# A change to a kernel

A Trainium2 kernel in Tile. Each change is traced through the code before it is run; then its result is given, and at the end why.

## The inputs

From the reference program:

~~~python
D_MODEL = 1024
BATCH = 1
SEQ = 1024
DEPTH = 1
HEAD_DIM = 64
POOL_WIDTH = D_MODEL // 4
POOL_WINDOWS = (2, 4, 8, 16)
POOL_GROUPS = len(POOL_WINDOWS)
POOL_GROUP_DIM = POOL_WIDTH // POOL_GROUPS
ATTN_WIDTH = D_MODEL - POOL_WIDTH
ATTN_HEADS = ATTN_WIDTH // HEAD_DIM
DILATION_CFG = ((128, 1), (512, 4), (2048, 16))
N_DIL = len(DILATION_CFG)
HEADS_PER_DIL = ATTN_HEADS // N_DIL
ATTN_OUT_WIDTH = HEADS_PER_DIL * HEAD_DIM
IN_PROJ_WIDTH = POOL_WIDTH + 3 * ATTN_WIDTH
OUT_PROJ_WIDTH = POOL_WIDTH + ATTN_OUT_WIDTH
ROT_DIM = HEAD_DIM // 4
ROPE_THETA = 500000.0
D_FF = 11 * D_MODEL // 4
CONV_WIDTH = 3
BLOCK = 128
NORM_EPS = 1e-6
N_MOD = 6
kernel_name = "hybrid_pool_dilated_attn_convffn_block"
_drawn_inputs = setup_inputs
def setup_inputs(seed: int = 0) -> dict:
    key = jax.random.key(seed)
    ks = jax.random.split(key, 20)
    f32 = jnp.float32
    nrm = lambda k, shape, s: jax.random.normal(k, shape, f32) * s
    L = DEPTH
    return {
        "x": nrm(ks[0], (BATCH, SEQ, D_MODEL), 1.0),
        "c": nrm(ks[1], (BATCH, D_MODEL), 1.0),
        "positions": jnp.broadcast_to(jnp.arange(SEQ, dtype=jnp.int32), (BATCH, SEQ)),
        "w_ada": nrm(ks[2], (L, D_MODEL, N_MOD * D_MODEL), D_MODEL ** -0.5),
        "b_ada": nrm(ks[3], (L, N_MOD * D_MODEL), 0.02),
        "g_pre_mix": 1.0 + nrm(ks[4], (L, D_MODEL), 0.05),
        "g_post_mix": 1.0 + nrm(ks[5], (L, D_MODEL), 0.05),
        "g_pre_ffn": 1.0 + nrm(ks[6], (L, D_MODEL), 0.05),
        "g_post_ffn": 1.0 + nrm(ks[7], (L, D_MODEL), 0.05),
        "w_in": nrm(ks[8], (L, D_MODEL, IN_PROJ_WIDTH), D_MODEL ** -0.5),
        "w_pool": nrm(ks[9], (L, POOL_GROUPS, POOL_GROUP_DIM, POOL_GROUP_DIM), POOL_GROUP_DIM ** -0.5),
        "b_pool": nrm(ks[10], (L, POOL_GROUPS, POOL_GROUP_DIM), 0.02),
        "pool_scale": 1.0 + nrm(ks[11], (L, POOL_WIDTH), 0.05),
        "w_out": nrm(ks[12], (L, OUT_PROJ_WIDTH, D_MODEL), OUT_PROJ_WIDTH ** -0.5),
        "w_up": nrm(ks[13], (L, D_MODEL, 2 * D_FF), D_MODEL ** -0.5),
        "conv_w": nrm(ks[14], (L, CONV_WIDTH, D_FF), CONV_WIDTH ** -0.5),
        "conv_b": nrm(ks[15], (L, D_FF), 0.02),
        "w_down": nrm(ks[16], (L, D_FF, D_MODEL), D_FF ** -0.5),
    }
def setup_inputs(seed=0):
    import zlib
    import numpy as np
    out = dict(_drawn_inputs(seed))
    spreads = {}
    factors = {'b_pool': 5.37, 'conv_b': 7.711}
    for name, (base, spread) in spreads.items():
        noise = np.random.default_rng([zlib.crc32(name.encode()), seed]).standard_normal(out[name].shape)
        drawn = base * np.exp(spread * noise) if base else spread * noise
        out[name] = __import__('jax').numpy.asarray(drawn.astype(out[name].dtype))
    for name, factor in factors.items():
        out[name] = (out[name] * factor).astype(out[name].dtype)
    return out
~~~

## The kernel

This version passes the check below. Parts that the changes do not touch are left out, as marked.

~~~python
from contextlib import ExitStack
import numpy as np
import concourse.bass as bass
import concourse.tile as tile
from concourse import mybir
from concourse._compat import with_exitstack
F32 = mybir.dt.float32
F32R = mybir.dt.float32r
I32 = mybir.dt.int32
AF = mybir.ActivationFunctionType
ALU = mybir.AluOpType
P = 128
S = 1024
D = 1024
NT = S // P
NK = D // P
DFF = 2816
NC_FF = DFF // P
EPS = 1e-6
NEG = -1e30
HD = 64
# ... lines 22 to 25 left out
def _two_pi_parts():
    rest, parts = 2.0 * np.pi, []
    for _ in range(4):
        e = np.floor(np.log2(rest)) - 7
        c = np.floor(rest / 2.0**e) * 2.0**e
        parts.append(float(c))
        rest -= c
    parts.append(float(np.float32(rest)))
    return parts
COLS = {}
def _layout():
    at = 0
    for name, n in (
        ("g_pre_mix", 8), ("g_post_mix", 8), ("g_pre_ffn", 8), ("g_post_ffn", 8), ("b_ada", 48), ("c", 8),
        ("b_pool", 2), ("pool_scale", 2), ("conv_b", NC_FF), ("conv_w0", NC_FF), ("conv_w1", NC_FF),
        ("conv_w2", NC_FF), ("freq", 8),
# ... lines 42 to 53 left out
NCONST = _const_layout()
LAST_X = (8, 6)
TURN_AT = ((5, 4, 0, 0), (6, 2, 0, 1), (6, 7, 1, 0), (7, 2, 1, 1), (8, 3, 2, 0), (8, 7, 2, 1), (9, 7, 3, 0), (10, 3, 3, 1))
START = "a0 x0 i0 x1 x2 x3 x4 x5 w0 a1 w1 a2 a3 w2 a4 a5 w3 a6 a7 x6 x7 m0"
WARM = (5, 5, 5)
NB = 2
NRM = 6
RT = 3
SPL = 3
MU = 2
LAG_0 = 8
ON_ACT = ((4, 0), (6, 1))
MSPL = 6
# ... lines 67 to 75 stand in the diff
SLOTS = ((2, 3), (4, 5), (0, 1), (6, 7))
LAG_QK, LAG_T, LAG_PV, LAG_AT, LAG_S, LAG_K, GAP = 9, 7, 4, 11, 16, 4, 4
@with_exitstack
def block_kernel(ctx: ExitStack, tc: tile.TileContext, x, pos, cols, rows, consts, w_ada_a, w_ada_b, w_in_u,
# ... lines 80 to 91 stand in the diff
        return PS[:, b, :] if n is None else PS[:, b, :n]
    def copy(eng, o, i):
        if eng is nc.scalar:
            nc.scalar.activation(o, i, AF.Copy)
        else:
            eng.tensor_copy(o, i)
    cst = cp.tile([P, NCONST], F32, name="cst")
    col = cp.tile([P, NCOL], F32, name="col")
    posi = cp.tile([P, NT], I32, name="posi")
    nc.sync.dma_start(col, cols)
    nc.sync.dma_start(posi, pos)
    early = CONST["band"][0]
    def cs(name):
        return cst[:, CONST[name][0]:CONST[name][1]]
    def cl(name, j=None):
        a, b = COLS[name]
        return col[:, a:b] if j is None else col[:, a + j:a + j + 1]
    ident, band, pairs = cs("ident"), cs("band"), cs("pairs")
    one = cp.tile([P, 1], F32, name="one")
    nc.vector.memset(one, 1.0)
    onesr = cp.tile([P, P], F32R, name="onesr")
    nc.vector.tensor_copy(onesr, one.to_broadcast([P, P]))
    ones = onesr.bitcast(F32)
    epst = cp.tile([P, 1], F32, name="epst")
    nc.vector.memset(epst, EPS)
    def root(ssq, n=1, scale=1.0 / D):
        sd = sp.tile([P, n], F32, name="sd", tag="sm_sd")
        nc.scalar.activation(sd, ssq, AF.Sqrt, bias=epst, scale=scale)
        return sd
    def newton(sd, mean, n=1):
        r0 = sp.tile([P, n], F32, name="r0", tag="sm_r0")
        nc.vector.reciprocal(r0, sd)
        v = sp.tile([P, n], F32, name="v", tag="sm_v")
        mean(v)
        for i in range(n):
            c = slice(i, i + 1)
            nc.vector.tensor_scalar(v[:, c], v[:, c], r0[:, c], r0[:, c], op0=ALU.mult, op1=ALU.mult)
        nc.vector.tensor_scalar(v, v, -0.5, 1.5, op0=ALU.mult, op1=ALU.add)
        return r0, v
    def rsqrt_parts(ssq, sd, n=1):
        return newton(sd, lambda v: nc.vector.tensor_scalar(v, ssq, 1.0 / D, EPS, op0=ALU.mult, op1=ALU.add), n)
# ... lines 133 to 135 left out
    def split(raw, wh, wl, hi_eng=None, lo_eng=None):
        copy(hi_eng or nc.scalar, wh, raw)
        (lo_eng or nc.vector).tensor_tensor(wl, raw, wh.bitcast(F32), ALU.subtract)
    def load_raw(src, n):
        raw = rp.tile([P, n], F32, name="raw", tag="raw")
        nc.sync.dma_start(raw, src)
        return raw
    def load_piece(src, n, lo_eng=None):
        raw = load_raw(src, n)
        wh = wp.tile([P, n], F32R, name="wh", tag="wh")
        wl = wp.tile([P, n], F32R, name="wl", tag="wl")
        split(raw, wh, wl, lo_eng=lo_eng)
        return wh, wl
    xv = x.rearrange("(t p) d -> p t d", p=P)
    def wide(name):
        parts = [r2.tile([P, 2, D], F32, name=f"{name}0", tag="r2a"), r2.tile([P, 2, D], F32, name=f"{name}1", tag="r2b"),
                 r2.tile([P, 4, D], F32, name=f"{name}2", tag="r2c")]
# ... lines 153 to 155 left out
    nc.scalar.activation(cact, cl("c"), AF.Silu)
# ... lines 157 to 167 left out
    hh = r1.tile([P, NK, S], F32R, name="hh", tag="ra")
    hl_ = [r1.tile([P, n, S], F32R, name="hl", tag=t) for n, t in ((4, "rb0"), (2, "rb1"), (2, "rb2"))]
# ... lines 170 to 174 left out
    def proj_mm(o, t, ws, k):
        wh, wl = ws[k // 2]
        c0 = (k % 2) * 384
        a, b = hh[:, k, t * P:(t + 1) * P], hl[k][:, t * P:(t + 1) * P]
        nc.tensor.matmul(o, a, wh[:, c0:c0 + 384], start=k == 0, stop=False)
        nc.tensor.matmul(o, a, wl[:, c0:c0 + 384], start=False, stop=False)
        nc.tensor.matmul(o, b, wh[:, c0:c0 + 384], start=False, stop=k == 7)
    NS = 6
    ET = mybir.EngineType
# ... lines 184 to 188 left out
    def angles():
        nc.vector.tensor_copy(posf, posi)
        nc.vector.tensor_tensor(ang, posf[:, :, None].to_broadcast([P, NT, 8]),
                                cl("freq")[:, None, :].to_broadcast([P, NT, 8]), ALU.mult)
        nc.vector.tensor_scalar(turns, ang, INV_2PI, MAGIC, op0=ALU.mult, op1=ALU.add)
        nc.vector.tensor_scalar(turns, turns, MAGIC, None, op0=ALU.subtract)
        for part in _two_pi_parts():
            nc.vector.scalar_tensor_tensor(ang, turns, -part, ang, op0=ALU.mult, op1=ALU.add)
        nc.vector.tensor_scalar(ang, ang, 3.1415925, -3.1415925, op0=ALU.min, op1=ALU.max)
        nc.scalar.activation(sin, ang, AF.Sin)
        nc.scalar.activation(cos, ang, AF.Sin, scale=0.5)
        nc.vector.tensor_mul(cos, cos, cos)
        nc.vector.tensor_scalar(cos, cos, -2.0, 1.0, op0=ALU.mult, op1=ALU.add)
    inner = ExitStack()
    bq = inner.enter_context(tc.tile_pool(name="bq", bufs=1))
    uscr = [None] + [tc.dram_tile([S, 2 * UW], F32, name=f"uscr{g}") for g in (1, 2)]
    vscr = [None] + [tc.dram_tile([S, P], F32, name=f"vscr{g}") for g in (1, 2)]
# ... lines 206 to 212 left out
    def evac(un, t, b):
        m, j = divmod(t, 2)
        if m not in un.qs:
            un.qs[m] = bq.tile([P, 2, 256], F32, name="qs", tag="qs", bufs=2)
        nc.scalar.activation(un.qs[m][:, j], PS[:, b, 0:256], AF.Copy)
        if un.g == 0:
            nc.vector.tensor_copy(un.V[:, t], PS[:, b, 256:384])
            return
        vs = bq.tile([P, P], F32, name="vs", tag="vs", bufs=3)
        nc.vector.tensor_copy(vs, PS[:, b, 256:384])
        if un.g == 1:
            dst = vscr[1].rearrange("(r n i) c -> n i r c", r=4, n=2)[t // 4, 32 * (t % 4):32 * (t % 4) + 32]
        else:
            dst = vscr[2].rearrange("(r i) c -> i r c", r=16)[8 * t:8 * t + 8]
        nc.sync.dma_start(dst, vs)
    def rope(un, m):
        q4 = un.qs[m].rearrange("p t (a d) -> p t a d", d=HD)
        t1, t2 = q4[:, :, :, 0:8], q4[:, :, :, 8:16]
        cb = cos[:, 2 * m:2 * m + 2, None, :].to_broadcast([P, 2, 4, 8])
        sb = sin[:, 2 * m:2 * m + 2, None, :].to_broadcast([P, 2, 4, 8])
        tm = bq.tile([P, 4, 2, 4, 8], F32, name="tm", tag="tm", bufs=2)
        nc.vector.tensor_mul(tm[:, 0], t1, cb)
        nc.vector.tensor_mul(tm[:, 1], t2, sb)
        nc.vector.tensor_mul(tm[:, 2], t2, cb)
        nc.vector.tensor_mul(tm[:, 3], t1, sb)
        nc.vector.tensor_sub(t1, tm[:, 0], tm[:, 1])
        nc.vector.tensor_add(t2, tm[:, 2], tm[:, 3])
    un = Unit(0, None)
    with tc.tile_pool(name="st", bufs=2) as st:
        wa, raws = [], []
        def load(what, i):
            if what == "x":
                nc.sync.dma_start(xt[i], xv[:, i])
            elif what == "i":
                nc.sync.dma_start(cst[:, :early], consts[:, :early])
            elif what == "m":
                nc.sync.dma_start(cst[:, early:], consts[:, early:])
            elif what == "w":
                raws.append(load_raw(w_in_u[0, :, 2 * i:2 * i + 2, :], 768))
            else:
                w = st.tile([P, 8, 256], F32, name="wa", tag="wa", bufs=3)
                nc.sync.dma_start(w, w_ada_a[i])
                wa.append(w)
# ... lines 256 to 261 left out
        def norm_b(t, n=1):
            r0, v = rsqrt_parts(ssq[:, t:t + n], roots[t], n)
            for i in range(n):
                if (t, i) in ON_ACT:
                    nc.vector.tensor_scalar_mul(v[:, i:i + 1], v[:, i:i + 1], r0[:, i:i + 1])
                    nc.scalar.activation(xt[t + i], xt[t + i], AF.Copy, scale=v[:, i:i + 1])
                else:
                    nc.vector.tensor_scalar(xt[t + i], xt[t + i], r0[:, i:i + 1], v[:, i:i + 1], op0=ALU.mult,
                                            op1=ALU.mult)
        def mods(kc, part):
# ... lines 272 to 275 left out
                accs[kc] = st.tile([P, 2, 256], F32, name="acc", tag="acc", bufs=2)
                for i in range(2):
                    nc.vector.tensor_scalar_mul(accs[kc][:, i], w[:, 4 * i], cact[:, 4 * i:4 * i + 1])
            for j in ((1,), (2, 3))[part]:
                for i in range(2):
                    kb = 4 * i + j
# ... lines 282 to 306 left out
        def h_rest(g):
            h32 = st.tile([P, 8, 256], F32, name="wa", tag="wa", bufs=3)[:, 0:4]
            for i in range(4):
                k = 4 * g + i
                nc.scalar.activation(h32[:, i], PS[:, 6 + i // 2, (i % 2) * 256:(i % 2) * 256 + 256], AF.Identity,
                                     bias=bcol[:, k:k + 1], scale=acol[:, k:k + 1])
# ... lines 313 to 319 left out
        def piece(j):
            wh = wp.tile([P, 768], F32R, name="wh", tag="wh")
            wl = wp.tile([P, 768], F32R, name="wl", tag="wl")
            split(raws[j], wh, wl)
            ws.append((wh, wl))
        def proj(kc, part, ts_=range(NS)):
            wh, wl = ws[kc // 2]
# ... lines 327 to 334 left out
        def h_chunk(kc):
            h32 = st.tile([P, NS * P], F32, name="h32", tag="h32")
            nc.scalar.activation(h32, PS[:, 6:8, :].rearrange("p a b -> p (a b)")[:, 0:NS * P], AF.Identity,
                                 bias=bcol[:, kc:kc + 1], scale=acol[:, kc:kc + 1])
# ... lines 339 to 408 left out
    def mod_acc(s, hf):
        acc = cp.tile([P, 512], F32, name="macc", tag="macc")
        for kb in range(8):
            raw = mr[0].tile([P, 512], F32, name="mraw", tag="mraw", bufs=2)
# ... lines 413 to 418 left out
    def mod_row(s, brow, grow, o, mb, hf, later):
        acc = mod_acc(s, hf)
        sl = slice(hf * 512, (hf + 1) * 512)
        parts = []
        def parted():
            for name in ("mah", "mal"):
                parts.append(mr[0].tile([P, 512], F32R, name=name, tag="mraw", bufs=2))
# ... lines 426 to 435 left out
    def mod_col(s, mb, hf, use, later):
        acc = mod_acc(s, hf)
# ... lines 438 to 448 left out
    PAD = 16
# ... lines 450 to 455 left out
        def after(self, lag, fn, ok=None):
# ... lines 457 to 474 left out
    def y_part(t, hf, i):
        pb, c = y_bank(t), ORDER[i]
        wh, wl = wo[c]
        sl = slice(hf * 512, (hf + 1) * 512)
# ... lines 479 to 482 left out
    with tc.tile_pool(name="bp", bufs=1) as bp, tc.manual_schedule(engines={ET.PE}):
# ... lines 484 to 544 left out
        def score(un, b):
# ... lines 546 to 550 left out
            pm = bp.tile([P, 2, 256], F32, name="pm", tag="pm", bufs=2)
            U = bp.tile([P, 2, UW], F32, name="U", tag="U" if g else "U0", bufs=4)
            for h in range(2):
                hs = slice(64 * h, 64 * h + 64)
                nc.tensor.matmul(PS[:, 2 + h, 0:nk * P], qT[hs, b * P:(b + 1) * P], kT[hs, k0 * P:(b + 1) * P],
                                 start=True, stop=True)
            for h in range(2):
                nc.vector.tensor_tensor_reduce(out=pm[:, h, 0:nk * P], in0=PS[:, 2 + h, 0:nk * P], in1=mask,
                                               op0=ALU.add, op1=ALU.max, scale=1.0, scalar=-3e38,
                                               accum_out=U[:, h, HD:HD + 1])
            nm = bp.tile([P, 2], F32, name="nm", tag="nm", bufs=2)
            nc.vector.tensor_scalar_mul(nm, U[:, :, HD], -0.125)
            for h in range(2):
                nc.scalar.activation(pm[:, h, 0:nk * P], pm[:, h, 0:nk * P], AF.Exp, bias=nm[:, h:h + 1],
                                     scale=0.125, accum_out=U[:, h, HD + 1:HD + 2])
# ... lines 566 to 568 left out
        def turn_p(un, b, pm, U, nk, k0):
            tbk = tbank()
            for h in range(2):
                for kb in range(nk):
                    i = h * nk + kb
                    nc.tensor.transpose(PS[:, tbk, i * P:(i + 1) * P], pm[:, h, kb * P:(kb + 1) * P], ident)
            pt = bp.tile([P, 512], F32, name="pt", tag="pt", bufs=2)
            copy(nc.scalar if b % 2 else nc.vector, pt[:, 0:2 * nk * P], bank(tbk, 2 * nk * P))
            Q.after(LAG_PV, lambda: weigh(un, b, pt, U, nk, k0))
        def weigh(un, b, pt, U, nk, k0):
            g = un.g
            for h in range(2):
                for kb in range(nk):
                    i = h * nk + kb
                    nc.tensor.matmul(PS[:, 6, h * HD:(h + 1) * HD], pt[:, i * P:(i + 1) * P],
                                     un.V[:, k0 + kb, h * HD:(h + 1) * HD], start=kb == 0, stop=kb == nk - 1)
            copy(nc.vector if b % 2 else nc.scalar, U[:, :, 0:HD], bank(6, P).rearrange("p (h d) -> p h d", h=2))
# ... lines 586 to 593 left out
        def merge(pr, b, U):
            us = [U]
            for g in (1, 2):
                R = bp.tile([P, 2, UW], F32, name="R", tag=f"R{g}", bufs=2)
                nc.sync.dma_start(R.rearrange("p h c -> p (h c)"), uscr[g][b * P:(b + 1) * P])
                us.append(R)
            sm = bp.tile([P, 3, 2], F32, name="sm", tag="sm", bufs=2)
            mx = bp.tile([P, 2], F32, name="mx", tag="mx", bufs=2)
# ... lines 602 to 605 left out
            nc.scalar.activation(sm, sm, AF.Exp, scale=0.125)
            dn = bp.tile([P, 4, 2], F32, name="dn", tag="dn", bufs=2)
# ... lines 608 to 612 left out
            nc.vector.tensor_mul(sm, sm, dn[:, 3:4].to_broadcast([P, 3, 2]))
            at = bp.tile([P, 2, HD], F32, name="at", tag="at", bufs=2)
            for h in range(2):
                nc.vector.tensor_scalar_mul(at[:, h], us[1][:, h, 0:HD], sm[:, 1, h:h + 1])
                for g in (2, 0):
                    nc.vector.scalar_tensor_tensor(at[:, h], us[g][:, h, 0:HD], sm[:, g, h:h + 1], at[:, h],
                                                   op0=ALU.mult, op1=ALU.add)
            Q.after(LAG_AT, lambda: turn_a(pr, b, at))
        def turn_a(pr, b, at):
            tbk = tbank()
            nc.tensor.transpose(bank(tbk, P), at.rearrange("p h d -> p (h d)"), ident)
            ch, cw = cat[2 + pr]
            sl = slice(b * P, (b + 1) * P)
            nc.scalar.activation(ch[:, sl], bank(tbk, P), AF.Copy)
            nc.vector.tensor_tensor(cw[:, sl], bank(tbk, P), ch[:, sl].bitcast(F32), ALU.subtract)
        wpd = bp.tile([P, 2, P], F32, name="wpd", tag="wpd")
        bps = bp.tile([P, 2], F32, name="bps", tag="bps")
        def pool_setup():
# ... lines 631 to 634 left out
            nc.vector.tensor_mul(bps, cl("b_pool"), cl("pool_scale"))
        def pool(c, w, u, lag):
            wh, wl = w
            nc.vector.memset(u[:, 0:PAD], 0.0)
            for hf in range(2):
                o = bank(hf)
                for k in range(NK):
                    a, b = hh[:, k, hf * 512:(hf + 1) * 512], hl[k][:, hf * 512:(hf + 1) * 512]
                    ks = slice(k * P, (k + 1) * P)
                    nc.tensor.matmul(o, wh[:, ks], a, start=k == 0, stop=False)
                    nc.tensor.matmul(o, wh[:, ks], b, start=False, stop=False)
                    nc.tensor.matmul(o, wl[:, ks], a, start=False, stop=k == 7)
                    Q.tick()
                nc.scalar.activation(u[:, PAD + hf * 512:PAD + (hf + 1) * 512], o, AF.Copy)
            sa = rp.tile([P, PAD + S], F32, name="sa", tag="raw")
            sb = rp.tile([P, PAD + S], F32, name="sb", tag="raw")
            nc.vector.memset(sa[:, 0:PAD], 0.0)
            nc.vector.memset(sb[:, 0:PAD], 0.0)
            src, dst = u, sa
            steps = 2 if c == 0 else 4
            for s in range(steps):
                prt = slice(64 if s == steps - 1 else 0, P)
                sh = 1 << s
                if s == steps - 1:
                    nc.scalar.activation(dst[0:64, PAD:], src[0:64, PAD:], AF.Copy)
                nc.vector.tensor_add(dst[prt, PAD:], src[prt, PAD:], src[prt, PAD - sh:PAD + S - sh])
                src, dst = dst, (sb if dst is sa else sa)
            iw = cs("invw")[:, c:c + 1]
            invn = cst[:, CONST["invn"][0] + 16 * c:CONST["invn"][0] + 16 * c + 16]
            nc.vector.scalar_tensor_tensor(dst[:, PAD + 16:], src[:, PAD + 16:], iw, u[:, PAD + 16:], op0=ALU.mult,
                                           op1=ALU.subtract)
            nc.vector.tensor_mul(dst[:, PAD:PAD + 16], src[:, PAD:PAD + 16], invn)
            nc.vector.tensor_sub(dst[:, PAD:PAD + 16], dst[:, PAD:PAD + 16], u[:, PAD:PAD + 16])
            ch = r2.tile([P, 2, S], F32R, name=f"cat{c}", tag="r2a" if c else "r2b")
# ... lines 669 to 671 left out
        def pool_mix(c, u, mix, hf):
            sl = slice(PAD + hf * 512, PAD + (hf + 1) * 512)
            nc.tensor.matmul(bank(7), wpd[:, c], mix[:, sl], start=True, stop=True)
            nc.scalar.activation(u[:, sl], bank(7), AF.Identity, bias=bps[:, c:c + 1], scale=cl("pool_scale", c))
            split(u[:, sl], *[x[:, hf * 512:(hf + 1) * 512] for x in cat[c]])
        prev = None
        for ui in range(5):
# ... lines 679 to 683 left out
            if ui == 1:
                catB = r2.tile([P, 2, 2, S], F32R, name="catB", tag="r2c")
# ... lines 686 to 689 left out
            if MU <= ui <= MU + 2:
                for hf in range(2):
                    due = Q.slot + MLAG[hf]
                    later = lambda f, ahead=False, due=due: Q.at(due - MSPL * ahead, f)
                    if ui > MU:
                        mod_col(ui - MU, 7, hf, fin_shift if ui == MU + 1 else fin_scale, later)
                    elif hf:
# ... lines 697 to 705 left out
        pool(1, wps[0], r2.tile([P, PAD + S], F32, name="u1", tag="r2b"), 14)
        wps.append(load_piece(w_in_p[0], 1024))
# ... lines 708 to 710 left out
        pool(0, wps[1], bp.tile([P, PAD + S], F32, name="u0", tag="V", bufs=2), 12)
        for t in range(3):
            if t == 2:
                tb[0] = 6
            for i in range(3):
                for hf in range(2):
                    y_part(t, hf, i)
                    Q.tick()
        Q.run(True)
    inner.close()
    half = [P, 4, S // 2]
    a1 = r1.tile([P, 2, 2, 4, S // 2], F32R, name="a1", tag="ra")
    raw_a = r1.tile([P, 2, 4, S // 2], F32, name="raw_a", tag="rb0")
    a22, a11 = raw_a[:, 0], raw_a[:, 1]
    a21, a12 = (r1.tile(half, F32, name="raw_b", tag=f"rb{i}") for i in (1, 2))
# ... lines 726 to 731 stand in the diff
    if True:
        ep = mid.enter_context(tc.tile_pool(name="ep", bufs=1))
        st8 = [{} for _ in range(NT)]
        def y_mm(t, lo, hi):
            for n in range(lo, hi):
                y_part(t, n % 2, n // 2)
        def y_stats(t):
            d = st8[t]
            yv = PS[:, y_bank(t):y_bank(t) + 2, :].rearrange("p a b -> p (a b)")
            d["xr"] = ep.tile([P, D], F32, name="xr", tag="xr", bufs=6)
            nc.sync.dma_start(d["xr"], xv[:, t])
            d["x1"] = ep.tile([P, D], F32, name="x1", tag="x1", bufs=2)
            d["q"] = ep.tile([P, 4], F32, name="q1", tag="q1", bufs=3)
            junk = ep.tile([P, D], F32, name="junk", tag="junk")
            nc.scalar.activation(junk, yv, AF.Square, accum_out=d["q"][:, 0:1])
            d["sd"] = root(d["q"][:, 0:1])
        def y_norm(t):
# ... lines 749 to 752 left out
            nc.vector.scalar_tensor_tensor(d["x1"], yv, d["q"][:, 1:2], gtg, op0=ALU.mult, op1=ALU.mult)
            nc.vector.tensor_add(d["x1"], d["x1"], d["xr"])
            nc.sync.dma_start(x1v[:, t], d["x1"])
        def x_stats(t):
            d = st8[t]
            junk = ep.tile([P, D], F32, name="junk", tag="junk")
            nc.scalar.activation(junk, d["x1"], AF.Square, accum_out=d["q"][:, 2:3])
            d["sd"] = root(d["q"][:, 2:3])
        def x_norm(t):
            d = st8[t]
            r0, v = rsqrt_parts(d["q"][:, 2:3], d["sd"])
            nc.vector.tensor_scalar(d["xr"], d["x1"], r0, v, op0=ALU.mult, op1=ALU.mult)
# ... lines 765 to 771 left out
        def h_split(m, r):
            cols = slice((m % 2) * 256, (m % 2) * 256 + 256)
            dst = (a11, a12, a21, a22)[2 * (m // 2) + r][:, :, cols]
            for i in range(4):
                k = 4 * r + i
                nc.scalar.activation(dst[:, i], PS[:, 6 + i // 2, (i % 2) * 256:(i % 2) * 256 + 256], AF.Identity,
                                     bias=bcol2[:, k:k + 1], scale=acol2[:, k:k + 1])
            if m < 2:
                _, h, l = A["11" if r == 0 else "12"][0]
                split(dst, h[:, :, cols], l[:, :, cols])
        lo_t, hi_t, all_t = slice(0, 256), slice(256, 512), slice(0, 512)
        SRC = {"22": a22, "s2": a11, "s3": a21, "s4": a12}
        def parts(name, cols):
            for k, h, l in A[name]:
                split(SRC[name][:, k:k + h.shape[1], cols], h[:, :, cols], l[:, :, cols])
        def side(name, k):
            for k0, h, l in reversed(A[name]):
                if k >= k0:
                    return h[:, k - k0], l[:, k - k0]
# ... lines 791 to 802 stand in the diff
        def up_load(c):
            wu[c] = load_piece(w_up[c, :, 0:2], 1024)
        TURNS = {(t, n): (m, r) for t, n, m, r in TURN_AT}
        up_load(0)
        up_load(1)
        with tc.manual_schedule(engines={ET.PE, ET.Activation, ET.DVE, ET.Pool}):
            def slot(key):
                if key in TURNS:
                    x_turn(*TURNS[key])
                    h_split(*TURNS[key])
            def step(t):
                y_stats(t)
# ... lines 815 to 819 left out
            root(cat[0][0][:, S - 1:S].bitcast(F32), scale=0.0)
            for t in range(3):
                y_mm(t, 6, 8)
                step(t)
            for t in range(3, NT):
                for n in range(8):
                    slot((t, n))
                    y_mm(t, n, n + 1)
                step(t)
            for c in range(AHEAD + 1):
                if c + 2 <= AHEAD:
                    up_load(c + 2)
# ... lines 832 to 838 stand in the diff
                        x_stats(NT - 1)
                        x_norm(NT - 1)
                        s1 = r2.tile([P, 2] + half[1:], F32R, name="s1", tag="r2c")
                        A["s1"] = [(0, s1[:, 0], s1[:, 1])]
                        SRC["s1"] = r2.tile(half, F32, name="s1t", tag="r2a")
                        pairs_of("s2")
                    wh, wl = (x[:, n * P:(n + 1) * P] for x in wu[c])
                    ah, al = side("11" if n < 4 else "12", n % 4)
                    o = bank(SLOTS[c][n // 4])
                    nc.tensor.matmul(o, wh, ah, start=n % 4 == 0, stop=False)
                    nc.tensor.matmul(o, wh, al, start=False, stop=False)
                    nc.tensor.matmul(o, wl, ah, start=False, stop=n % 4 == 3)
            mid.close()
            fp = ctx.enter_context(tc.tile_pool(name="fp", bufs=1))
            p0 = fp.tile([P, 4, 512], F32R, name="p0")
            raws = [rp.tile([P, 2, 512], F32, name="raws", tag="raw") for _ in range(2)]
            rb4 = fp.tile(half, F32, name="rb4")
            cv = fp.tile([P, S], F32, name="cv")
            VV = fp.tile([P, 2, S], F32, name="VV")
            GG = fp.tile([P, 2, S], F32, name="GG")
            q2 = fp.tile([P, 8, 8], F32, name="q2")
            raw4 = [fp.tile(half, F32, name="ra4"), rb4]
            t2r = cp.tile([P, 512], F32, name="t2r", tag="macc")
            UU = cp.tile([P, 2, 512], F32, name="UU", tag="gtg")
            nc.sync.dma_start(raw4[0], w_up[0])
            raws = pool_r = [t[:, i] for t in raws for i in range(2)]
            at = {"p": 0, "r": 0}
            b11, b21, b12, b22 = (raw4[0][:, i] for i in range(4))
            W, TR = {}, {}
            def start_sum(n, o, a, b):
                TR[n, 0] = o
                nc.vector.tensor_tensor(o, a, b, ALU.add)
            def start_piece(n, src):
                W[n, 0] = new_piece()
                split(src, *W[n, 0])
            def first(c):
                if c >= NC_FF:
                    return
                a, b = (bank(x) for x in SLOTS[c % 4])
                copy(nc.scalar, UU[:, c % 2], a)
                nc.vector.tensor_add(GG[:, c % 2, 0:512], UU[:, c % 2], b)
            ring = [(p0[:, 2 * i], p0[:, 2 * i + 1]) for i in range(2)]
            def extend(of, key, new):
                k = at[key] % len(of)
                of[:] = new + of[k:] + of[:k]
                at[key] = 0
# ... lines 885 to 924 stand in the diff
        def load4(c):
            if c < NC_FF:
# ... lines 927 to 933 stand in the diff
                if c:
                    total("t4", c - 1, t2r, raw4[(c - 1) % 2][:, 1])
                if c:
                    load4(c + 1)
                total("t1", c, b11, b12)
                key, src = "t1", TR["t1", c]
            elif n == 6:
                total("t2", c, TR["t1", c], b22)
                key, src = "t2", t2r
            elif n in (1, 2):
                W[n, c] = fetch(w_up[c, :, n - 1])
                return
            elif n == 3:
                key, src = 3, b22
            elif n == 7:
                total("t3", c, b12, b22)
                key, src = "t3", TR["t3", c]
            else:
                if c == NC_FF - 1:
                    total("t4", c, t2r, b21)
# ... lines 954 to 1035 stand in the diff
                for ks in [(0, 1)] + [(k,) for k in range(2, NC_FF - ENDS)] + [tuple(range(NC_FF - ENDS, NC_FF))]:
                    out.append((p, ks))
            return out
# ... lines 1039 to 1075 stand in the diff
            for i, k in enumerate(ks):
                (gh, gl), (wh, wl) = DW[p, k][0], DW[p, k][1 + hf]
                s, e = first and i == 0, last and i == len(ks) - 1
# ... lines 1079 to 1084 stand in the diff
            junk = cv[:, sl]
            nc.scalar.activation(junk, o, AF.Square, accum_out=d["q"][:, hf:hf + 1])
            nc.vector.tensor_mul(d["yg"][:, sl], o, gtf[:, sl])
        def y_end(d, t):
            q = d["q"]
            nc.vector.tensor_scalar(q[:, 2:3], q[:, 0:1], 1.0 / D, EPS, op0=ALU.mult, op1=ALU.add)
            sd = sp.tile([P, 1], F32, name="sd", tag="sm_sd")
            nc.scalar.activation(sd, q[:, 1:2], AF.Sqrt, bias=q[:, 2:3], scale=1.0 / D)
            r0, v = newton(sd, lambda v: nc.vector.tensor_scalar(v, q[:, 1:2], 1.0 / D, q[:, 2:3], op0=ALU.mult,
                                                                 op1=ALU.add))
            nc.vector.tensor_scalar_mul(q[:, 3:4], v, r0)
            for hf in range(2):
                sl = slice(hf * 512, (hf + 1) * 512)
# ... lines 1098 to 1104 stand in the diff
            done += len(ks)
            if len(ks) == 1:
                for t in range(4):
                    for hf in range(2):
                        down(p, t, hf, ks, False, False)
                continue
            for t in range(4):
                d = {}
                if ks[0]:
                    T = 4 * p + t
                    d["xr"] = raw4[1][:, 2 * (T % 2):2 * (T % 2) + 2].rearrange("p a b -> p (a b)")
                    nc.sync.dma_start(d["xr"], x1v[:, T])
                    d["q"] = q2[:, T]
                    d["yg"] = GG[:, T % 2]
                for hf in range(2):
                    down(p, t, hf, ks, ks[0] == 0, ks[0] > 0)
                    if ks[0]:
                        y_half(d, t, hf)
                if ks[0]:
                    y_end(d, T)
def _host(inputs):
# ... lines 1126 to 1129 left out
    cols = np.concatenate(
        [chunks(f["g_pre_mix"][0]), chunks(f["g_post_mix"][0]), chunks(f["g_pre_ffn"][0]), chunks(f["g_post_ffn"][0]),
         chunks(f["b_ada"][0]), chunks(f["c"][0]), chunks(f["b_pool"][0].reshape(-1)), chunks(f["pool_scale"][0]),
         chunks(f["conv_b"][0]), chunks(f["conv_w"][0, 0]), chunks(f["conv_w"][0, 1]), chunks(f["conv_w"][0, 2]),
         np.broadcast_to(freq, (P, 8))],
        axis=1)
    rows = np.concatenate([f["b_ada"][0].reshape(6, D), f["g_post_mix"], f["g_post_ffn"]], axis=0)
# ... lines 1137 to 1155 left out
    w_up = f["w_up"][0].reshape(2, 4, P, 2, NC_FF, P).transpose(4, 2, 3, 0, 1, 5).reshape(NC_FF, P, 4, 512)
    return {
        "x": f["x"][0], "pos": f["positions"][0].reshape(NT, P).T, "cols": cols, "rows": rows, "consts": consts,
        "w_ada_a": w_ada_a, "w_ada_b": w_ada_b, "w_in_u": w_in_u, "w_in_p": w_in_p,
        "w_pool": f["w_pool"][0].reshape(2, P, 64), "w_out": f["w_out"][0].reshape(4, P, 1024), "w_up": w_up,
        "w_down": f["w_down"][0].reshape(NC_FF, P, 1024),
    }
def kernel(**inputs):
# ... lines 1164 to 1167 left out
    for name, a in _host(inputs).items():
        a = np.ascontiguousarray(a)
        arrays[f"in_{name}_dram"] = a
        args.append(nc.dram_tensor(f"in_{name}_dram", a.shape, mybir.dt.from_np(a.dtype), kind="ExternalInput").ap())
    args.append(nc.dram_tensor("out_0_dram", (1, S, D), F32, kind="ExternalOutput").ap()[0])
# ... lines 1173 to 1176 left out
~~~

## The check

Each version is built for the chip and then run in the instruction-level simulator with its race detector on. The run must end, and the outputs must be finite and agree with the reference within bounds. A version can fail by a data race, a semaphore race, a deadlock, NaN or inf, wrong values, a read of memory that it has not written, or a refusal by the build. The simulator fills memory that was never written with NaN and refuses most reads of bytes that still belong to an earlier tile. Tile gives a tile its slot at its first write; tiles of one tag take their slots in the order in which the code first writes them, while other ready work may be reordered; a deadlock over slots is found when the kernel is built. The race detector takes semaphore waits and drains, with what follows from them, as order. Queue order serves between TensorE's matmuls and transposes, except in the row-tile case below; on another engine it does not order a compute instruction's write after an earlier compute instruction's read, whatever the distance. It also counts as data races, when nothing orders them, two engines on one PSUM bank and 32-partition quadrant, reads included; two matmuls from different row tiles of one tiling mode into one bank and quadrant; and two Pool instructions in which different Q7 cores both read or both write the same 16 partitions, the cores being counted from each operand's start partition. A wait on an engine's compute instruction covers its earlier compute instructions. Most reads of SBUF or PSUM bytes last written under another tensor's name are refused, padding included.

## Change 1, to the kernel above

~~~diff
--- before.py
+++ after.py
@@ -67,9 +67,7 @@
 MLAG = (20, 48)
 SPACE = 3
 AHEAD = 3
-GATE_AT = 16
-SKIP = (0, 7, 14)
-LAST_4 = 0
+LAST_4 = 5
 ENDS = 4
 LEAD = 6
 RAWS = 4
@@ -80,12 +78,12 @@
                  w_in_p, w_pool, w_out, w_up, w_down, out):
     nc = tc.nc
     cp = ctx.enter_context(tc.tile_pool(name="cp", bufs=1))
-    sp = ctx.enter_context(tc.tile_pool(name="sp", bufs=2))
-    rp = ctx.enter_context(tc.tile_pool(name="rp", bufs=2))
     r1 = ctx.enter_context(tc.tile_pool(name="r1", bufs=1))
     mr = [None]
     r2 = ctx.enter_context(tc.tile_pool(name="r2", bufs=1))
+    sp = ctx.enter_context(tc.tile_pool(name="sp", bufs=2))
     wp = ctx.enter_context(tc.tile_pool(name="wp", bufs=6))
+    rp = ctx.enter_context(tc.tile_pool(name="rp", bufs=2))
     pp = ctx.enter_context(tc.tile_pool(name="pp", bufs=1, space=bass.MemoryType.PSUM))
     PS = pp.tile([P, 8, 512], F32, name="PS")
     def bank(b, n=None):
@@ -726,6 +724,8 @@
     A = {n: [(0, a1[:, i, 0], a1[:, i, 1])] for i, n in enumerate(("11", "12"))}
     def f32(x):
         return x.bitcast(F32)
+    gscr = tc.dram_tile([NC_FF, P, S], F32, name="gscr")
+    gtf_d = tc.dram_tile([1, D], F32, name="gtf_d")
     x1d = tc.dram_tile([S, D], F32, name="x1d")
     x1v = x1d.rearrange("(t p) d -> p t d", p=P)
     mid = ExitStack()
@@ -791,12 +791,14 @@
         def pairs_of(name):
             tiles = [[wp.tile([P, 2, 512], F32R, name=name + x, tag="w" + x) for x in "hl"] for _ in range(2)]
             A[name] = [(2 * i, *t) for i, t in enumerate(tiles)]
-        def sums(cols):
-            m11, m12, m21, m22, m1 = (x[:, :, cols] for x in (a11, a12, a21, a22, SRC["s1"]))
+        def first_sums(cols):
+            m11, m21, m22, m1 = (x[:, :, cols] for x in (a11, a21, a22, SRC["s1"]))
             nc.vector.tensor_sub(m1, m22, m21)
             nc.vector.tensor_sub(m21, m11, m21)
+        def sum2(cols):
+            m11, m1 = a11[:, :, cols], SRC["s1"][:, :, cols]
             nc.vector.scalar_tensor_tensor(m11, m1, -1.0, m11, op0=ALU.mult, op1=ALU.subtract)
-            return m11, m12
+            return m11, a12[:, :, cols]
         def sum4(m11, m12):
             nc.vector.scalar_tensor_tensor(m12, m11, -1.0, m12, op0=ALU.mult, op1=ALU.subtract)
         wu = {}
@@ -832,7 +834,8 @@
                 for n in range(8):
                     slot((8 + c, n))
                     if (8 + c, n) == TURN_AT[-2][:2]:
-                        sum4(*sums(lo_t))
+                        first_sums(lo_t)
+                        late = [sum2(lo_t)]
                         parts("s1", lo_t)
                         parts("s2", lo_t)
                     if (8 + c, n) == LAST_X:
@@ -885,40 +888,85 @@
             def new_piece():
                 at["p"] += 1
                 return ring[(at["p"] - 1) % len(ring)]
-            late = sums(hi_t)
+            USES = {1: ("11", 1, 0), 2: ("12", 2, 1), 3: ("s4", 3, 1), 4: ("22", "t4", 0), 5: ("s1", "t1", 1),
+                    6: ("s2", "t2", 0), 7: ("s3", "t3", 0)}
+            def product(n, c):
+                a, w, b = USES[n]
+                wh, wl = W.pop((w, c))
+                o = bank(LAST_4 if (n, c) == (4, NC_FF - 1) else SLOTS[c % 4][b])
+                for k in range(4):
+                    ks = slice(k * P, (k + 1) * P)
+                    ah, al = side(a, k)
+                    nc.tensor.matmul(o, wh[:, ks], ah, start=k == 0, stop=False)
+                    nc.tensor.matmul(o, wh[:, ks], al, start=False, stop=False)
+                    nc.tensor.matmul(o, wl[:, ks], ah, start=False, stop=k == 3)
+            lo, hi = slice(0, 512), slice(512, 1024)
+            def evac(n, c):
+                a, b = (bank(x) for x in SLOTS[c % 4])
+                u, v = UU[:, c % 2], VV[:, c % 2]
+                if n == 6:
+                    nc.vector.tensor_add(u, u, a)
+                    nc.vector.tensor_add(v[:, hi], u, b)
+                elif n == 3:
+                    nc.vector.tensor_add(v[:, lo], v[:, hi], b)
+                elif n == 7:
+                    nc.vector.tensor_add(u, u, a)
+                    nc.vector.tensor_add(v[:, hi], v[:, hi], a)
+                elif n == 4:
+                    if c == NC_FF - 1:
+                        a = bank(LAST_4)
+                    g = GG[:, c % 2]
+                    nc.vector.tensor_add(g[:, hi], u, a)
+                    nc.scalar.activation(cv, g, AF.Identity, bias=cl("conv_b", c), scale=cl("conv_w2", c))
+                    nc.vector.scalar_tensor_tensor(cv[:, 1:], g[:, :S - 1], cl("conv_w1", c), cv[:, 1:], op0=ALU.mult,
+                                                   op1=ALU.add)
+                    nc.vector.scalar_tensor_tensor(cv[:, 2:], g[:, :S - 2], cl("conv_w0", c), cv[:, 2:], op0=ALU.mult,
+                                                   op1=ALU.add)
+                    nc.scalar.activation(cv, cv, AF.Gelu_apprx_tanh)
+                    nc.vector.scalar_tensor_tensor(cv, cv, -1.0, v, op0=ALU.mult, op1=ALU.mult)
+                    nc.sync.dma_start(gscr[c], cv)
+            first_sums(hi_t)
             parts("s1", hi_t)
             start_sum("t1", raws[0], b11, b12)
             start_piece("t1", raws[0])
+            late.append(sum2(hi_t))
             first(0)
+            product(5, 0)
             parts("s2", hi_t)
             start_sum("t2", t2r, raws[0], b22)
             start_piece("t2", t2r)
-            sum4(*late)
+            product(6, 0)
+            for m in late:
+                sum4(*m)
             pairs_of("s4")
             parts("s4", all_t)
             more = r1.tile(half, F32R, name="more", tag="rb2")
             extend(ring, "p", [(more[:, 2 * i], more[:, 2 * i + 1]) for i in range(2)])
             start_piece(3, b22)
+            evac(6, 0)
+            product(3, 0)
             pairs_of("s3")
             parts("s3", all_t)
             start_sum("t3", raws[1], b12, b22)
             start_piece("t3", raws[1])
+            evac(3, 0)
+            product(7, 0)
             A["22"] = [(0, *(r2.tile(half, F32R, name="b22", tag=t) for t in ("r2a", "r2b")))]
             parts("22", all_t)
+            evac(7, 0)
+            first(1)
             more = r1.tile([P, 8, 512], F32R, name="more", tag="rb0")
             extend(ring, "p", [(more[:, 2 * i], more[:, 2 * i + 1]) for i in range(3)])
             at["r"] = 2
-            gate_w = more[:, 6], more[:, 7]
+            gate_w = [(more[:, 6], more[:, 7])]
             gm_all = r1.tile(half, F32, name="gm", tag="rb1")
             gm = [gm_all[:, i] for i in range(4)]
-    gscr = tc.dram_tile([NC_FF, P, S], F32, name="gscr")
-    gtf_d = tc.dram_tile([1, D], F32, name="gtf_d")
     with tc.manual_schedule(engines={ET.PE}):
         def new_raw():
             at["r"] += 1
             return pool_r[(at["r"] - 1) % len(pool_r)]
-        def fetch(src):
-            r, w = new_raw(), new_piece()
+        def fetch(src, w=None):
+            r, w = new_raw(), w or new_piece()
             nc.sync.dma_start(r, src)
             split(r, *w)
             return w
@@ -927,7 +975,7 @@
                 nc.sync.dma_start(raw4[c % 2], w_up[c])
         def total(n, c, a, b):
             t = TR[n, c] = t2r if n == "t2" else new_raw()
-            nc.gpsimd.tensor_tensor(t, a, b, ALU.add)
+            (nc.vector if n == "t4" and c == 0 or n != "t4" and c == 1 else nc.gpsimd).tensor_tensor(t, a, b, ALU.add)
         def prep(n, c):
             b11, b21, b12, b22 = (raw4[c % 2][:, i] for i in range(4))
             if n == 5:
@@ -954,82 +1002,29 @@
                 key, src = "t4", TR["t4", c]
             W[key, c] = new_piece()
             split(src, *W[key, c])
-        USES = {1: ("11", 1, 0), 2: ("12", 2, 1), 3: ("s4", 3, 1), 4: ("22", "t4", 0), 5: ("s1", "t1", 1),
-                6: ("s2", "t2", 0), 7: ("s3", "t3", 0)}
-        def product(n, c):
-            a, w, b = USES[n]
-            wh, wl = W.pop((w, c))
-            o = bank(LAST_4 if (n, c) == (4, NC_FF - 1) else SLOTS[c % 4][b])
-            for k in range(4):
-                ks = slice(k * P, (k + 1) * P)
-                ah, al = side(a, k)
-                nc.tensor.matmul(o, wh[:, ks], ah, start=k == 0, stop=False)
-                nc.tensor.matmul(o, wh[:, ks], al, start=False, stop=False)
-                nc.tensor.matmul(o, wl[:, ks], ah, start=False, stop=k == 3)
-        lo, hi = slice(0, 512), slice(512, 1024)
-        def evac(n, c):
-            a, b = (bank(x) for x in SLOTS[c % 4])
-            u, v = UU[:, c % 2], VV[:, c % 2]
-            if n == 6:
-                nc.vector.tensor_add(u, u, a)
-                nc.vector.tensor_add(v[:, hi], u, b)
-            elif n == 3:
-                nc.vector.tensor_add(v[:, lo], v[:, hi], b)
-            elif n == 7:
-                nc.vector.tensor_add(u, u, a)
-                nc.vector.tensor_add(v[:, hi], v[:, hi], a)
-            elif n == 4:
-                if c == NC_FF - 1:
-                    a = bank(LAST_4)
-                g = GG[:, c % 2]
-                nc.vector.tensor_add(g[:, hi], u, a)
-                nc.scalar.activation(cv, g, AF.Identity, bias=cl("conv_b", c), scale=cl("conv_w2", c))
-                nc.vector.scalar_tensor_tensor(cv[:, 1:], g[:, :S - 1], cl("conv_w1", c), cv[:, 1:], op0=ALU.mult,
-                                               op1=ALU.add)
-                nc.vector.scalar_tensor_tensor(cv[:, 2:], g[:, :S - 2], cl("conv_w0", c), cv[:, 2:], op0=ALU.mult,
-                                               op1=ALU.add)
-                nc.scalar.activation(cv, cv, AF.Gelu_apprx_tanh)
-                nc.vector.scalar_tensor_tensor(cv, cv, -1.0, v, op0=ALU.mult, op1=ALU.mult)
-                nc.sync.dma_start(gscr[c], cv)
-        steps, done, FIRST = [], AHEAD, {}
+        steps, FIRST = [], {}
         for c in range(NC_FF):
-            one = []
-            if c not in SKIP and done < NC_FF - 1:
-                done += 1
-                one = [done]
-            ahead = [(n, k) for n in (2, 1) for k in one]
-            old = [(4, c - 1)] * (c > 0)
-            if c in SKIP or not ahead:
-                steps += [(5, c), (6, c)] + old + [(3, c), (7, c)]
-            else:
-                steps += [(5, c)] + old + [(6, c)] + ahead + [(3, c), (7, c)]
-            FIRST[len(steps) - 3 + (len(ahead) == 0)] = c + 1
+            ahead = [(n, c + AHEAD) for n in (2, 1)] * (0 < c < NC_FF - AHEAD)
+            steps += [(5, c)] + [(4, c - 1)] * (c > 0) + [(6, c)] + ahead + [(3, c), (7, c)]
+            FIRST[len(steps) - 3] = c + 1
         steps.append((4, NC_FF - 1))
         def gate_acc(hf, kb, c):
-            raw, acc = gm[kb % 2], gm[2]
-            if kb == 0:
-                nc.vector.tensor_copy(gm_all[:, 0:3, 0:1], UU[:, c % 2, None, 0:1].to_broadcast([P, 3, 1]))
+            raw, acc = gm[0], gm[1 + hf]
+            nc.vector.tensor_copy(raw[:, 0:1], UU[:, c % 2, 0:1])
             nc.sync.dma_start(raw, w_ada_b[3, hf, kb])
             if kb == 0:
                 nc.vector.tensor_scalar_mul(acc, raw, cact2[:, 0:1])
             else:
                 nc.vector.scalar_tensor_tensor(acc, raw, cact2[:, kb:kb + 1], acc, op0=ALU.mult, op1=ALU.add)
-        def gate_sum(hf, c):
-            o = bank(SLOTS[(c + 2) % 4][1])
+        def gate_sum(hf):
+            o = bank(pair(0)[hf])
             for i in range(2):
-                nc.tensor.matmul(o, onesr, gate_w[i], start=i == 0, stop=i == 1)
+                nc.tensor.matmul(o, onesr, gate_w[hf][i], start=i == 0, stop=i == 1)
             row, sl = gm[3][0:1], slice(hf * 512, (hf + 1) * 512)
             for i, op in enumerate((ALU.add, ALU.mult)):
-                nc.sync.dma_start(gm[i][0:1], rows[5 + 2 * i:6 + 2 * i, sl])
-                nc.vector.tensor_tensor(row, row if i else o[0:1], gm[i][0:1], op)
+                nc.sync.dma_start(gm[0][0:1], rows[5 + 2 * i:6 + 2 * i, sl])
+                nc.vector.tensor_tensor(row, row if i else o[0:1], gm[0][0:1], op)
             nc.sync.dma_start(gtf_d[:, sl], row)
-        EXTRA = {}
-        for hf, c in ((0, GATE_AT), (1, GATE_AT + 3)):
-            i = steps.index((5, c))
-            EXTRA[i] = [lambda hf=hf, c=c: gate_sum(hf, c)]
-            EXTRA[i - 4] = [lambda: split(gm[2], *gate_w)]
-            for kb in range(8):
-                EXTRA[i - 14 + kb] = [lambda hf=hf, kb=kb, c=c: gate_acc(hf, kb, c)]
         def dn_steps():
             out = []
             for p in range(2):
@@ -1039,37 +1034,13 @@
         dsteps = dn_steps()
         dq = [(p, k) for p, ks in dsteps for k in ks]
         DW = {}
-        def prep_down(i):
+        def prep_down(i, pieces=(None,) * 3):
             if i < len(dq):
                 p, k = dq[i]
-                DW[p, k] = [fetch(gscr[k, :, p * 512:(p + 1) * 512])] + [fetch(w_down[k, :, h * 512:(h + 1) * 512])
-                                                                         for h in range(2)]
-        for i, (n, c) in enumerate(steps):
-            for f in EXTRA.get(i, ()):
-                f()
-            if i == 0:
-                load4(1)
-                for k in range(4, LEAD):
-                    prep(*steps[k])
-            if i + LEAD < len(steps):
-                prep(*steps[i + LEAD])
-            elif (i + LEAD - len(steps)) % 3 == 0:
-                if len(pool_r) == RAWS:
-                    extend(pool_r, "r", [raw4[0][:, j] for j in range(4)])
-                    last = r1.tile([P, 16, 512], F32R, name="last", tag="ra")
-                    extend(ring, "p", [(last[:, 2 * i], last[:, 2 * i + 1]) for i in range(8)])
-                prep_down((i + LEAD - len(steps)) // 3)
-            product(n, c)
-            evac(n, c)
-            first(FIRST.get(i, NC_FF))
-        ready, done = (LEAD + 2) // 3, 0
-        for t in ("r2a", "r2b"):
-            t = r2.tile(half, F32R, name="tail", tag=t)
-            extend(ring, "p", [(t[:, 2 * i], t[:, 2 * i + 1]) for i in range(2)])
-        gtf = VV[:, 0]
-        nc.sync.dma_start(gtf, gtf_d.to_broadcast([P, D]))
+                sources = [gscr[k, :, p * 512:(p + 1) * 512]] + [w_down[k, :, h * 512:(h + 1) * 512] for h in range(2)]
+                DW[p, k] = [fetch(s, w) for s, w in zip(sources, pieces)]
         def pair(t):
-            return SLOTS[(3, 2, 0, 1)[t]]
+            return SLOTS[(2, 3, 0, 1)[t]]
         def down(p, t, hf, ks, first, last):
             o = bank(pair(t)[hf])
             ts_ = slice(t * P, (t + 1) * P)
@@ -1079,6 +1050,51 @@
                 nc.tensor.matmul(o, gh[:, ts_], wh, start=s, stop=False)
                 nc.tensor.matmul(o, gh[:, ts_], wl, start=False, stop=False)
                 nc.tensor.matmul(o, gl[:, ts_], wh, start=False, stop=e)
+        def begin(t):
+            for hf in range(2):
+                down(0, t, hf, (0, 1), True, False)
+        begun = []
+        done = AT_0 = 4
+        for i in range(AT_0, AT_0 + LEAD):
+            prep(*steps[i])
+        for i, (n, c) in enumerate(steps):
+            if i < AT_0:
+                continue
+            if i + LEAD < len(steps):
+                prep(*steps[i + LEAD])
+            if (i - 10) % 7 == 0 and (i - 10) // 7 < 16:
+                gate_acc((i - 10) // 56, (i - 10) // 7 % 8, c)
+            if i == len(steps) - 5 or i == len(steps) - 2:
+                prep_down(3 - (i < len(steps) - 2))
+            product(n, c)
+            evac(n, c)
+            first(FIRST.get(i, NC_FF))
+            if (n, c) == (1, NC_FF - 1):
+                last = r1.tile([P, 16, 512], F32R, name="last", tag="ra")
+                own = [(last[:, 2 * k], last[:, 2 * k + 1]) for k in range(8)]
+                extend(ring, "p", [own.pop()])
+                gate_w.append(own.pop())
+                for hf in range(2):
+                    split(gm[1 + hf], *gate_w[hf])
+            if (n, c) == (3, NC_FF - 4) or (n, c) == (7, NC_FF - 4):
+                prep_down(n == 7, own[3 * (n == 7):][:3])
+            if (n, c) == (4, NC_FF - 4):
+                gate_sum(0)
+                gate_sum(1)
+            if n == 6 and c >= NC_FF - AHEAD:
+                begin(c - NC_FF + AHEAD)
+        begin(3)
+        extend(pool_r, "r", [raw4[0][:, j] for j in range(4)])
+        for t in ("r2a", "r2b"):
+            t = r2.tile(half, F32R, name="tail", tag=t)
+            extend(ring, "p", [(t[:, 2 * i], t[:, 2 * i + 1]) for i in range(2)])
+        for _ in range(6):
+            wh, wl = (wp.tile([P, 2, 512], F32R, name="tail", tag=t) for t in ("wh", "wl"))
+            extend(ring, "p", [(wh[:, i], wl[:, i]) for i in range(2)])
+        extend(ring, "p", own)
+        ready, done = 4, 2
+        gtf = VV[:, 0]
+        nc.sync.dma_start(gtf, gtf_d.to_broadcast([P, D]))
         def y_half(d, t, hf):
             sl = slice(hf * 512, (hf + 1) * 512)
             o = bank(pair(t)[hf])
@@ -1098,7 +1114,7 @@
                 nc.vector.scalar_tensor_tensor(d["yg"][:, sl], d["yg"][:, sl], q[:, 3:4], d["xr"][:, sl], op0=ALU.mult,
                                                op1=ALU.add)
                 nc.sync.dma_start(out[t * P:(t + 1) * P, sl], d["yg"][:, sl])
-        for p, ks in dsteps:
+        for p, ks in dsteps[1:]:
             while ready < done + 6:
                 prep_down(ready)
                 ready += 1
~~~

### Trace

1. Hunks in order.
- Constants: `GATE_AT` and `SKIP` go; `LAST_4` changes from bank 0 to bank 5.
- Pools: `sp` and `rp` open after `r2` and `wp`, with the same sizes and a new stack order.
- `gscr` and `gtf_d` (DRAM) are made earlier.
- `sums` is cut into `first_sums` and `sum2`, touching a11, a12, a21, a22 and s1.
- The `TURN_AT[-2]` slot now leaves the fourth sum in `late`.
- The FFN start: `USES`, `product` and `evac` move up, chunk 0 runs inline on banks 2 and 3, and `first(1)` is added. `gate_w` becomes a list and `fetch` takes an optional piece.
- `total` picks Vector for some early sums.
- The step list, `gate_acc`, `gate_sum`, `prep_down`, `pair`, `begin` and the main loop are rewritten. The old `if i == 0:` block goes, and tail pieces come from r2a, r2b, wh and wl.
- The last loop runs over `dsteps[1:]`.

2. `LAST_4 = 5`. Chunk 21 uses `SLOTS[1]` = (4, 5). Product (3,21) writes bank 5 and `evac(3,21)` reads it. (7,21) writes bank 4, then (4,21) writes bank 5 and `a = bank(LAST_4)` reads it. By then bank 5 has been emptied by the step-3 evacuation, and Tile draws the dependency on PS. This closes.

3. Pool order. Nothing grows: tags, bufs and shapes are the same. `fp` still opens after `mid.close()`. No sum is needed.

4. The cut of `sums`. Low half: `first_sums(lo_t)` writes s1 and m21, then `sum2(lo_t)` turns m11 into the second sum, and the parts of s1 and s2 are taken. The high half has the same order, with `parts("s1", hi_t)` between the two calls; that reads s1 only. `sum4` then runs for both halves of `late` before `parts("s4", all_t)`. a12 is read under the name "12" by earlier splits only. The values agree with the old order.

5. Chunk 0 by hand. `first(0)` reads banks 2 and 3. `product(5,0)` writes bank 3 and `product(6,0)` writes bank 2. `evac(6,0)` reads both. `product(3,0)` writes bank 3 and is evacuated, then `product(7,0)` writes bank 2 and is evacuated. W keys: ("t1",0), ("t2",0), (3,0) and ("t3",0) are each set by a `start_piece` before being popped. The ring has two pieces for t1 and t2, two from rb2 for 3 and t3, then three more from rb0. `more` on rb2 follows `parts("s4", all_t)`, the last reader of a12; rb0 follows `parts("22", all_t)`, the last reader of a22. `first(1)` writes UU[:,1] and GG[:,1] from banks 4 and 5, which chunk 1 filled. This closes.

6. The step list. c = 0 gives (5,0), (6,0), (3,0), (7,0) at i = 0..3, so `AT_0 = 4` starts at (5,1). For c = 1: (5,1), (4,0), (6,1), (2,4), (1,4), (3,1), (7,1), at i = 4..10. `ahead` runs for c = 1..18 and so covers chunks 4..21. Chunk c+3 goes to the slot of c-1, freed by `evac(4, c-1)`. Length: 4 + 18·7 + 3·5 + 1 = 146. `FIRST` lands on (1,c), or on (6,c) without ahead. Both are after (4,c-1), the last user of UU[:, (c+1)%2]. This closes.

7. The preps. The loop `for i in range(AT_0, AT_0 + LEAD): prep(*steps[i])` calls `prep(5, 1)` first. What data does it read? `b11, b21, b12, b22 = (raw4[c % 2][:, i] for i in range(4))` with c = 1 is `raw4[1]`, which is `rb4`. Then come `total("t4", 0, t2r, raw4[0][:, 1])`, `load4(2)` into `raw4[0]`, and `total("t1", 1, b11, b12)`, which reads `rb4[:, 0]` and `rb4[:, 2]`.

8. Who wrote `rb4`? Its creation is `rb4 = fp.tile(half, F32, name="rb4")`. The only direct load ahead of `prep(5, 1)` is `nc.sync.dma_start(raw4[0], w_up[0])`, which fills the other buffer. `load4(c)` writes `raw4[c % 2]`. The calls left are those in `prep(5, c)`, guarded by `if c:`, with argument c + 1, so the smallest is `load4(2)`, into `raw4[0]`. The removed main loop held
`if i == 0: load4(1)`,
the only call with argument 1. Could the call have moved? The added lines of the FFN start hold `product`, `evac` and `first(1)`, and none loads `w_up[1]`. The new loop has `begun = []`, `done = AT_0 = 4` and the preps. Could a left-out line hold it? From the creation of `fp` to the main loop the text is continuous across printed lines and hunks, and the hunk offsets (927 to 975, 954 to 1002) leave no unseen change. Nothing writes `rb4` before `prep(5, 1)`.

9. What does the read meet? `rb4` has no first write at that point. Its pool opens after `mid` closes, so its bytes are either those left by tiles such as those of `ep` or bytes never written. Either way the tensor is read under its name with no write before it. The first writer in program order is `load4(3)` in `prep(5, 2)`, which comes later. No schedule can put that ahead, since it would have to pass the earlier reads. This holds on every schedule. `prep(3,1)` reads `b22` of the same buffer, equally unwritten.

10. The remaining places. Begun pairs: `begin(0)` after (6,19) uses banks 0 and 1, free since `evac(4,18)` and after both `gate_sum` reads. `begin(1)` uses 6 and 7 after (4,19). `begin(2)` uses 2 and 3 after (4,20). `begin(3)` uses 4 and 5 after (4,21). Each down group starts once per bank with `start` on k = 0, and later ones continue it with False, from `dsteps[1:]`.

11. `last` on tag "ra" reuses a1 after (1,21), the last use of "11" and "12". `own` has 8 pieces: one to the ring, one to the gate, three each to `prep_down(0)` and `prep_down(1)`, and `own[3:6]` is within 6. `gate_acc` runs at i = 10, 17, ..., 115, eight for each half, before the `split` of `gm[1 + hf]`. `prep_down(2)` falls at i = 141 and `prep_down(3)` at 144. `ready = 4` agrees.

12. `total` on Vector for t4 of chunk 0 and for t1, t2 and t3 of chunk 1: SBUF fp32 inputs and output, legal there.

13. Weighing. Bank reuse, rings and gate sums close. The load of `w_up[1]` into `raw4[1]` is lost with the `i == 0` block, and the read in `total("t1", 1, b11, b12)` comes first of anything that depends on it. The forecast is a refused read of an unwritten tile, ahead of any NaN it might spread.

Verdict before the run: it reads memory that it has not written, or goes out of bounds (chance of passing: 3 in 100).

### Result

The version read memory that it had not written, or went out of bounds.

~~~text
RuntimeError: Attempt to read data for sbuf tensor rb4_4771 (id: 736) accessed memory that's potentially conflicting with
  - xr_4338 (line 741, id: 673)
~~~

## Trying a fix

Steps 7 to 9 found this fault: `rb4_4771` (id 736) is `raw4[1]`, read by `prep(5, 1)` before any write. Its bytes still carry `xr_4338` (id 673, line 741), an `ep` tile. The patch puts the lost `load4(1)` before the prep loop.

~~~diff
--- before.py
+++ after.py
@@ -1056,4 +1056,5 @@
         begun = []
         done = AT_0 = 4
+        load4(1)
         for i in range(AT_0, AT_0 + LEAD):
             prep(*steps[i])
~~~

The load writes all four blocks of `rb4` before `prep(5, 1)` sums blocks 0 and 2, and Tile makes the sums wait for it. `load4(2)` still follows the reads of `raw4[0]`, and no space is added. Seven ring pieces hold the seven pending operands at the first product, and eight suffice at the tail. The remaining risk is a fault in the rewritten gate or tail that this read hid; their recount closes, so a pass is likely. Chance of passing: 87 in 100.

The patched version gave wrong values.

~~~text
output 0 (1, 1024, 1024): relative error 9.584e-02 (under 2e-2 is asked for); farthest at (0, 891, 275): 0.4058440923690796 for 2.790660858154297
~~~

### A second try, on top of the first

The first fault is gone; a second one that it hid now shows. The message gives relative error 9.584e-02 and the farthest element at token 891, in the half that product 4 feeds through `g[:, hi]`. `pool_r` has four raws. At i = 129, (7,18), `prep(5, 20)` takes one for `TR["t4", 19]` and the next for t1 of chunk 20. The same iteration ends with `prep_down(1)`, which takes three: the other two, then the t4 one again, for a `w_down` half. Only at i = 130 does `prep(4, 19)` split that raw, so product (4,19) gets `w_down` as its weights. Tile keeps the program order of conflicting accesses, so no race shows. The change placed this call. It must follow `prep(4, 19)` and precede `begin(0)` at i = 132; after (4,18), i = 131, t1 is consumed too. The call at (3,18) and the later ones hit no pending sum.

~~~diff
--- before.py
+++ after.py
@@ -1078,6 +1078,6 @@
                 for hf in range(2):
                     split(gm[1 + hf], *gate_w[hf])
-            if (n, c) == (3, NC_FF - 4) or (n, c) == (7, NC_FF - 4):
-                prep_down(n == 7, own[3 * (n == 7):][:3])
+            if (n, c) == (3, NC_FF - 4) or (n, c) == (4, NC_FF - 4):
+                prep_down(n == 4, own[3 * (n == 4):][:3])
             if (n, c) == (4, NC_FF - 4):
                 gate_sum(0)
~~~

At the end of i = 131, t4 of chunk 19 is split and t2 of chunk 20 has read t1, so all four raws are free to rotate. The pieces are still `own[3:6]`, and `DW[0, 1]` exists before `begin(0)` one step later. The ring count and space stay the same. What remains is a further wrong value in the left-out lines or the tail; token 891 and the size of the error fit this single fault. Chance of passing: 92 in 100.

The patched version passed the check.

The two runs confirm both edits in turn: the first ended the refused read, the second the wrong values; the patched version was not run on a chip. Both faults are cured. The second edit issues the `prep_down(1)` loads two steps nearer to `begin(0)`. "It must follow `prep(4, 19)`" is too strong: beside `prep_down(0)` at (3,18), before `prep(5, 20)` makes the sum, serves too. "Their recount closes" was false of the raws.

## Why change 1 failed

The deciding rule for the first fault is the check's own: most reads of SBUF or PSUM bytes last written under another tensor's name are refused. Before the change, the main loop's `if i == 0:` block loaded `w_up[1]` ahead of the preps for chunk 1. A chip would be harmed too (not run): the code would use leftover bytes, such as `xr` rows, as chunk 1's up-projection weights, in its `t1`, `t2`, `t3`, `t4` and plain `b22` pieces.

The second fault has another rule. A list of buffers handed out in rotation holds a value only for as many takes as it has entries, and Tile orders a new write after the uses that come earlier in the program, so a use written later gets the new data. Before the change, `prep_down` ran in the loop only once `i + LEAD` had passed the end of `steps`, so no prep of a step still to come could have a sum waiting in `pool_r`.

The trace in hindsight. The forecast was right on the refused read. Step 8 decided it, by listing every `load4` call left and finding none with argument 1; step 7 had found the read in `prep(5, 1)`. The result narrows the doubt of step 9 about what the bytes held: some of them at least belonged to an `xr` tile of `ep`.

Two side statements are false. Step 13 says that the rings close, but the raw buffers of `pool_r` do not. The run of the first try ended in wrong values, and the patched version passed once `prep_down(1)` came after the pending sum had been split.

Step 6 says "`FIRST` lands on (1,c)". In block c the step at that index is (1, c + 3): block 1 holds (1,4), and block 18 holds (1,21). It still comes after (4, c-1), so the conclusion about `UU` holds. The length of 146, the `gate_acc` trips from 10 to 115 and the `prep_down` indices 141 and 144 recount correctly. No finding rested on a left-out line.

To carry over. When a change deletes a loop's first-trip block or starts the loop at a later index, list each load that block issued and find its new place ahead of the first read, for each half of a double buffer separately. When it moves a call that takes buffers from a rotating list, count the takes between each pending value's write and its last read.
